# A change to a kernel

A Trainium2 kernel in raw Bass. Each change is traced through the code before it is run; then its result is given, and at the end why.

## The inputs

From the reference program:

~~~python
D_MODEL = 1024
BATCH = 1
SEQ = 256
DEPTH = 2
CTX_LEN = 256
GRID_W = 64
HEAD_DIM = 64
NA_WIDTH = D_MODEL // 2
NA_HEADS = NA_WIDTH // HEAD_DIM
NA_WIN_ROWS = 8
NA_WIN_COLS = 16
NA_QCB = 16
NA_KCB = 32
RW_WIDTH = D_MODEL // 4
RW_HEADS = RW_WIDTH // HEAD_DIM
RW_DECAY_RANK = 64
RW_A_RANK = 64
RW_GATE_RANK = 128
RW_LORA = RW_DECAY_RANK + RW_A_RANK + RW_GATE_RANK
RW_IN = 3 * RW_WIDTH + 2 * RW_LORA
RW_GN_EPS = 64e-5
CV_WIDTH = D_MODEL // 4
CV_CONV_LEN = 31
MIX_WIDTH = NA_WIDTH + RW_WIDTH + CV_WIDTH
IN_WIDTH = 3 * NA_WIDTH + RW_IN + 2 * CV_WIDTH
D_FF = 2816
N_EXPERTS = 8
TOP_K = 2
D_FF_EXPERT = 3584
MOE_BLOCK = 128
N_DENSE_LAYERS = (DEPTH + 1) // 2
N_MOE_LAYERS = DEPTH // 2
RMS_EPS = 1e-6
LN_EPS = 1e-5
D_MIX = D_MODEL
N_Q_HEADS = 8
N_KV_HEADS = 2
GQA_GROUP = N_Q_HEADS // N_KV_HEADS
ATTN_W = N_Q_HEADS * HEAD_DIM
KV_W = N_KV_HEADS * HEAD_DIM
N_SG_HEADS = 4
SG_W = N_SG_HEADS * HEAD_DIM
SG_CHUNK = 128
N_CONV_GROUPS = 4
CONV_K = 3
Q_BLOCK = 128
def setup_inputs(seed=0):
    out = dict(first_inputs(seed))
    for name, value in second_inputs(seed + 1).items():
        if name != "x":
            out[name + "_2"] = value
    return out
def setup_inputs(seed=0):
    import zlib
    import numpy as np
    out = dict(_drawn_inputs(seed))
    spreads = {}
    factors = {'norm1_g': 4.32,
     'na_rpb': 8.0,
     'rw_w2': 3.552,
     'rw_k_k': 3.847,
     'rw_k_a': 3.358,
     'rw_gn_g': 5.64,
     'rw_gn_b': 5.291,
     'cv_dw_b': 4.106,
     'cv_ln_g': 8.0,
     'cv_ln_b': 6.199,
     'norm1_g_2': 3.796,
     'q_norm_g_2': 86.993,
     'k_norm_g_2': 83.574,
     'sg_norm_g_2': 45.24,
     'norm2_g_2': 19.362,
     'norm2_g': 3.282,
     'sg_b_2': 4.489}
    for name, (base, spread) in spreads.items():
        noise = np.random.default_rng([zlib.crc32(name.encode()), seed]).standard_normal(out[name].shape)
        drawn = base * np.exp(spread * noise) if base else spread * noise
        out[name] = jnp.asarray(drawn.astype(out[name].dtype))
    for name, factor in factors.items():
        out[name] = (out[name] * factor).astype(out[name].dtype)
    return out
~~~

## The kernel

This version passes the check below. Parts that the changes do not touch are left out, as marked.

~~~python
from contextlib import ExitStack
import numpy as np
import concourse.bass as bass
from concourse import mybir
F32 = mybir.dt.float32
F32R = mybir.dt.float32r
ACT = mybir.ActivationFunctionType
ALU = mybir.AluOpType
AX = mybir.AxisListType
P = 128
D = 1024
KT = D // P
CTX, LAT = 256, 256
T = CTX + LAT
DH = 64
DEPTH = 2
NA_H, NA_W = 8, 512
RW_W, RW_IN = 256, 1280
CV_TAPS, CV_PAD = 31, 15
D_FF, D_FFE, N_EXP = 2816, 3584, 8
# ... lines 21 to 27 stand in the diff
NEG = -1.0e30
FF_UNITS, FFE_UNITS = D_FF // UNIT, D_FFE // UNIT
MOD_PARTS = 6 * D // UNIT
SG_CHUNK = 128
ARENA, OUT_AT, GLU_AT, ROOT_AT, PROBS_AT = 26784, 18592, 21536, 22048, 22680
CHUNKS = [list(range(NCH)), [3, 2, 1, 0, 7, 6, 5, 4]]
P1 = {}
_at = 0
for _name, _n in [("norm1_g", 8), ("norm2_g", 8), ("mod_b", 48), ("mu_prev", 10), ("mu_next", 10),
                  ("w0", 4), ("a0", 4), ("k_k", 2), ("k_a", 2), ("r_k", 2), ("gn_g", 2), ("gn_b", 2),
                  ("cv_b", 2), ("cv_g", 2), ("cv_beta", 2), ("cv_w", 2 * CV_TAPS), ("final_g", 8)]:
    P1[_name] = (_at, _at + _n)
    _at += _n
P1_COLS = _at
P2 = {}
_at = 0
for _name, _n in [("norm1_g", 8), ("norm2_g", 8), ("q_g", 1), ("k_g", 1), ("sg_g", 2), ("conv_w", 6),
                  ("ffn_w", 3 * 44)]:
    P2[_name] = (_at, _at + _n)
    _at += _n
P2_COLS = _at
CON = {}
_at = 0
for _name, _n in [("mean_d", 128), ("head_sum", 128), ("ident", 128), ("eye64", 64), ("mask_zr", 512),
                  ("mask_d", 256), ("mask_l", 256), ("mask_dt", 256), ("not_first", 512), ("swap", 128),
                  ("cos", 256), ("sin", 256), ("win", 64), ("out_win", 64), ("sel", 512),
                  ("eps", 8), ("iota", 8), ("mean_cv", 128), ("ones", 128),
                  ("before", 128), ("slot", 128), ("fold", 4)]:
    CON[_name] = (_at, _at + _n)
    _at += _n
CON_COLS = _at
EPS_RMS, EPS_LN, EPS_GN, EPS_KK = 0, 1, 2, 3
def constants():
# ... lines 61 to 82 left out
    axis, half, freq = f // 32, (f % 32) // 16, f % 16
# ... lines 84 to 88 left out
    put("sin", (np.sin(ang) * np.where(half == 0, -1.0, 1.0)[:, None]).astype(np.float32))
    partner = np.where(half == 0, p + 16, p - 16)
# ... lines 91 to 97 left out
    lo, _ = CON["eps"]
# ... lines 99 to 125 left out
def build(nc, parts, xt_in, ct_in, con_in, par1_in, par2_in, lora_in, gate2_in, router_in, bias_in,
# ... lines 127 to 202 left out
    def load_parts(sp, count):
        for _ in range(count):
# ... lines 205 to 207 left out
            sp.dma_start(slots[:, n % RING, :], parts[n - stream["skew"], :, :]).then_inc(loaded[n % RING].h, 16)
            stream["put"] += 1
    def load_looped(sp, trips):
        n0 = stream["put"]
        with sp.Fori(0, trips) as i:
            for j in range(RING):
                n = n0 + j
                sp.wait_ge(used.h, i * RING + (n - RING + 1))
                sp.dma_start(slots[:, n % RING, :], parts[bass.ds(i * RING + (n - stream["skew"]), 1), :, :]
# ... lines 217 to 240 left out
    AHEAD = 2
    class Ahead:
        def __init__(self, high, taken, split_here, shared=False, count=AHEAD):
            self.count = count
            self.high, self.first, self.here, self.shared = high, stream["got"] + taken, split_here, shared
        def split_high(self, act):
            for j in range(self.count):
                n = self.first + j
                act.wait_ge(loaded[n % RING].h, 16 * (n // RING + 1))
                if self.shared:
                    act.wait_ge(used.h, n - self.high.shape[1] + 1)
                act.activation(self.high[:, j, :], slots[:, n % RING, :], ACT.Copy).then_inc(w_high.h, w_high.one())
        def split_low(self, dve):
            for j in range(self.count):
                n = self.first + j
                dve.wait_ge(w_high.h, w_high.at(self.here + j + 1))
                dve.tensor_tensor(low_slots[:, n % RING, :], slots[:, n % RING, :], self.high[:, j, :].bitcast(F32),
                                  ALU.subtract).then_inc(w_low.h, w_low.one())
# ... lines 259 to 308 left out
    class Normed:
# ... lines 310 to 317 left out
            act.activation(root[:, 0:n], bank(MEAN)[:, 0:n], ACT.Sqrt, bias=eps(EPS_RMS)).then_inc(self.rooted.h, self.rooted.one())
        def invert(self, dve):
            r = root[:, self.cols[0] - self.stat.lo:self.cols[1] - self.stat.lo]
            dve.wait_ge(self.rooted.h, self.rooted.at(1))
            dve.reciprocal(r, r).then_inc(self.inverse.h, self.inverse.one())
            dve.wait_ge(self.inverse.h, self.inverse.at(self.nth + 1))
        def scale(self, dve, k, dst):
            for s in self.streams:
                c = slice(s * CTX, (s + 1) * CTX)
                r = slice(s * CTX - self.stat.lo, (s + 1) * CTX - self.stat.lo)
                ins = dve.scalar_tensor_tensor(dst[:, k, c], xT[:, k, c], self.gain(k, s), root[:, r], ALU.mult, ALU.mult)
            ins.then_inc(self.scaled.h, self.scaled.one())
        def high(self, act, k):
            act.wait_ge(self.scaled.h, self.scaled.at(KT * self.nth + k + 1))
            _, high, low = halves_of["h"]
            if self.shift:
                for s in self.streams:
                    c = slice(s * CTX, (s + 1) * CTX)
                    ins = act.activation(high[:, k, c], hT[:, k, c], ACT.Identity, bias=self.shift(k, s))
            else:
                c = slice(*self.cols)
                ins = act.activation(high[:, k, c], hT[:, k, c], ACT.Copy)
            ins.then_inc(t_high.h, t_high.one())
        def low(self, dve, k):
            dve.wait_ge(t_high.h, t_high.at(KT * self.nth + k + 1))
            _, high, low = halves_of["h"]
            if self.shift:
                for s in self.streams:
                    c = slice(s * CTX, (s + 1) * CTX)
                    ins = dve.scalar_tensor_tensor(low[:, k, c], hT[:, k, c], self.shift(k, s), high[:, k, c].bitcast(F32),
                                                   ALU.add, ALU.subtract)
            else:
# ... lines 350 to 358 stand in the diff
            if not self.inverted:
                self.invert(dve)
            for k in range(KT + 1):
                if k < KT:
                    self.scale(dve, k, hT)
                if k:
                    self.low(dve, k - 1)
    class Halved:
        def on_act(self, act):
            pass
        def on_dve(self, dve):
            pass
    class Modulation:
        def __init__(self, runs, early=()):
            self.runs = runs
            self.tiles = [(l, t) for l, lo, hi in runs for t in range(lo, hi)]
            self.n = len(self.tiles) // 2
            self.place = list(early) + [stream["got"] + j for j in range(self.n - len(early))]
            self.copied, self.turned, self.next = S("mod_row_copied"), S("mod_turned"), 0
            self.copied_before = self.copied.m
            self.rows = v3(mod_rows[:, :], 2)
            stream["got"] += self.n - len(early)
        def turn(self, pe, m):
            for j in range(2):
                at = 256 + 2 * (4 * m + j)
                o = bank(7)[:, at:at + 8].rearrange("p (w s) -> p w s", w=2)[:, :, 0:2]
                mm = pe.matmul(o, self.rows[:, m % 2, j * P:(j + 1) * P], C("fold"), start=True, stop=True)
            return mm
        def half(self, pe):
            m, quarter = divmod(self.next, 4)
            self.next += 1
            if 2 * m >= self.n:
                return
            if not quarter and m:
                pe.wait_ge(self.copied.h, self.copied_before + m)
                self.turn(pe, m - 1)
            w = [v3(take_part(pe, self.place[2 * m + i]), KT) for i in range(2)]
            c3 = v3(ct[:, :], KT)
            for j in range(4):
                k = 4 * (j % 2) + quarter
                mm = pe.matmul(bank(7)[32 * j:32 * j + 32, 0:UNIT], c3[:, k, :], w[j // 2][:, k, :],
                               start=quarter == 0, stop=quarter == 3, tile_position=(0, 32 * j))
            if quarter == 3:
                used.one(2)
                mm.then_inc(used.h, 2)
# ... lines 404 to 406 left out
        def copy(self, act, m):
            act.wait_ge(used.h, self.place[2 * m + 1] + 1)
            act.activation(self.rows[:, m % 2, :], bank(7)[:, 0:UNIT], ACT.Copy)\
                .then_inc(self.copied.h, self.copied.one())
# ... lines 411 to 430 left out
    def modulation(runs, ready, x_loaded, late, normed, next_high):
        mod, stat = Modulation(runs), normed.stat
        ahead = Ahead(next_high, 0, 0, count=1)
        @block.sync
        def _(sp):
            load_parts(sp, mod.n)
        @block.tensor
        def _(pe):
# ... lines 439 to 441 left out
            for _ in range(2 * mod.n):
                mod.half(pe)
            mod.last(pe)
        @block.scalar
        def _(act):
# ... lines 447 to 453 left out
            for m in range(mod.n // 2):
                mod.copy(act, m)
# ... lines 456 to 458 left out
        def _(dve):
# ... lines 460 to 471 left out
            mod.store(dve)
# ... lines 473 to 479 left out
    def project(tiles, tokens, which, high, after=None):
        ready, free = S("tile_ready"), {"act": S("tile_free_act"), "dve": S("tile_free_dve")}
        first = stream["got"]
        n_parts = tiles[-1]["part"] + 1
        closes = [t + 1 == len(tiles) or tiles[t + 1]["part"] != tiles[t]["part"] for t in range(len(tiles))]
        _, x_high, x_low = halves_of[which]
        depth, ahead = high.shape[1], stream["ahead"]
        @block.sync
        def _(sp):
            load_parts(sp, n_parts)
        @block.scalar
        def _(act):
            if not ahead:
                split_high(act, high, first, 0)
            tokens.on_act(act)
# ... lines 495 to 497 left out
        def _(dve):
            if not ahead:
                split_low(dve, high, first, 0)
            tokens.on_dve(dve)
            for m in range(max(ahead, 1), depth):
                split_low(dve, high, first + m, m)
        def next_high(act, t):
            m = tiles[t]["part"] + depth
            if closes[t] and m < n_parts:
                split_high(act, high, first + m, m)
        def next_low(dve, t):
            m = tiles[t]["part"] + depth
            if closes[t] and m < n_parts:
                split_low(dve, high, first + m, m)
        @block.tensor
        def _(pe):
            freed = {"act": 0, "dve": 0}
            def terms(t, k, wh, wl):
# ... lines 516 to 527 left out
                if k == KT - 1:
                    done = used if closes[t] else ready
                    mm.then_inc(done.h, done.one())
            opening = [t for t in range(len(tiles)) if tiles[t]["part"] == 0]
            wh, wl = (v3(w, KT) for w in take_split_part(pe, high, first, 0))
            for k in range(KT):
                if not isinstance(tokens, Halved):
# ... lines 535 to 537 left out
            part = 0
            for t in range(len(opening), len(tiles)):
                if tiles[t]["part"] != part:
                    part = tiles[t]["part"]
                    wh, wl = (v3(w, KT) for w in take_split_part(pe, high, first + part, part))
# ... lines 543 to 550 left out
        stream["got"] += n_parts
        def tile_done(t):
            if closes[t]:
                return used.h, first + tiles[t]["part"] + 1
            return ready.h, ready.at(sum(not c for c in closes[:t + 1]))
        return tile_done, free, next_high, next_low
    class Taps:
# ... lines 558 to 560 left out
        def some(self, dve, count):
            tap, acc = S("cv_tap"), self.acc
            for t in range(self.next, min(self.next + count, CV_TAPS)):
# ... lines 564 to 572 left out
            self.next = min(self.next + count, CV_TAPS)
    def out_project(cols, next_high_buf, n_parts=4):
        here = (0, cols[1] - cols[0])
        tiles = [dict(part=p, j=j, cols=here, owner="dve") for p in range(n_parts) for j in range(2)]
# ... lines 577 to 586 left out
        tile_done, free, next_high, next_low = project(tiles, Halved(), "mix",
                                                       Arena(12288).take_split(3 * PART, 3), after)
        lo, hi = cols
        ahead = Ahead(next_high_buf, 0, n_parts - stream["ahead"]) if next_high_buf is not None else None
        @block.scalar
        def _(act):
            stat.warm(act)
            for t in range(len(tiles)):
                next_high(act, t)
# ... lines 596 to 617 left out
        stream["ahead"] = AHEAD if ahead else 0
# ... lines 619 to 621 left out
    def feed_forward(kind, n_units, c0, residual, tokens, behind=None, stat=None, next_high=None, taps=None, last=False):
# ... lines 623 to 628 left out
        assert stream["ahead"] == AHEAD
        _, x_high, x_low = halves_of["h"]
        ahead = Ahead(next_high or high, 3 * n_units, 3 * n_units - AHEAD, next_high is None) if not last else None
# ... lines 632 to 663 left out
        def _(pe):
# ... lines 665 to 669 left out
            def opening():
                pe.wait_ge(ac.h, ac.at(1))
                two = [[v3(w, KT) for w in take_split_part(pe, high, B + m, m)] for m in range(2)]
                for k in range(KT):
                    if tokens:
# ... lines 675 to 726 left out
        def _(act):
# ... lines 728 to 755 left out
            def between(act):
                if behind:
                    behind.on_act(act)
# ... lines 759 to 761 left out
            if tokens:
                tokens.on_act(act)
# ... lines 764 to 773 left out
        def _(dve):
# ... lines 775 to 779 left out
            if tokens:
                tokens.on_dve(dve)
# ... lines 782 to 809 left out
                dve.tensor_tensor(hid_low[:, U % 2, :], hid[:, U % 2, :], hid_high[:, U % 2, :].bitcast(F32),
                                  ALU.subtract).then_inc(ac.h, ac.one(times))
                split(3 * U + 4, i, times)
            over_units(dve, body, 1, behind.on_dve if behind else None)
            if ahead:
                ahead.split_low(dve)
            for m in range(KT):
                if m == KT - 2:
                    dve.wait_ge(used.h, B + 3 * N)
                elif m % 2 == 0:
                    dve.wait_ge(y_done.h, y_done.at(m // 2 + 1))
                residual(dve, m, y(m)).then_inc(added.h, added.one())
        stream["got"] += 3 * N
        if stat:
            @block.gpsimd
            def _(pool):
                stat.fold(pool)
        end_phase()
        stream["ahead"] = AHEAD if ahead else 0
        return stat
    def wide_feed_forward(normed, residual, stat, next_high):
        n_units, n_hid = FF_UNITS, 2 * FF_UNITS
        n_parts, first_down = 2 * n_units + (2 * n_hid) // 4, 2 * n_units
        high = ff_high("silu")
        hid = [b for at, n in ((0, 8), (10240, 12), (20480, 2)) for b in
               [Arena(at + 512 * i).take(512) for i in range(n)]]
        hid_pair = lambda u: [Arena(at + 512 * (2 * u - t0)).take(1024) for at, t0, n in ((0, 0, 8), (10240, 8, 12), (20480, 20, 2))
                              if t0 <= 2 * u < t0 + n][0]
        sg = Arena(16384).take(1024)
        h_high, h_low = ([v3(arena_split[:, at:at + 1024], 2)[:, i, :] for at in ats for i in range(2)]
                         for ats in ((18432, 0), (19456, 1024)))
        half_at = lambda e: e % 4 if e >= n_ent - 4 else e % 2
        n_ent = 2 * n_hid
# ... lines 843 to 849 stand in the diff
        def entry_done(e):
            return (used.h, B + first_down + e // 4 + 1) if e % 4 == 3 else (ent.h, ent.at(e - e // 4 + 1))
        @block.sync
        def _(sp):
            load_parts(sp, n_parts)
        @block.tensor
        def _(pe):
            def take(m):
                return take_split_part(pe, high, B + m, m)
            def terms(o, wh, wl, j, k):
                for n, (w, x) in enumerate(((wh, x_high), (wh, x_low), (wl, x_high))):
                    mm = pe.matmul(o, w[:, k, j * P:(j + 1) * P], x[:, k, :], start=k == 0 and n == 0,
                                   stop=k == KT - 1 and n == 2)
                return mm
            two = [[v3(w, KT) for w in take(m)] for m in range(2)]
            for k in range(KT):
                pe.wait_ge(t_low.h, t_low.at(k + 1))
                for which in range(2):
                    for j in range(2):
                        mm = terms(unit_bank(0, 2 * which + j), *two[which], j, k)
                    if k == KT - 1:
                        mm.then_inc(used.h, used.one())
            for u in range(1, n_units):
                for which in range(2):
                    wh, wl = (v3(w, KT) for w in take(2 * u + which))
                    if u >= 2 and not which:
                        pe.wait_ge(hp.h, hp.at(u - 1))
                    for j in range(2):
                        for k in range(KT):
                            mm = terms(unit_bank(u, 2 * which + j), wh, wl, j, k)
                    mm.then_inc(used.h, used.one())
            def down(e, wh, wl, t):
# ... lines 882 to 901 left out
            wh, wl = (v3(w, 4) for w in take(n_parts - 1))
# ... lines 903 to 914 left out
        def _(act):
            def split(m):
                if m < n_parts:
# ... lines 918 to 923 left out
            normed.on_act(act)
# ... lines 925 to 952 left out
        def _(dve):
            def split(m):
                if m < n_parts:
# ... lines 956 to 988 left out
            for t in range(4):
                if t < 3:
                    dve.wait_ge(y_done.h, y_done.at(t + 1))
                else:
                    dve.wait_ge(used.h, B + n_parts)
                put(4 + t)
        stream["got"] += n_parts
# ... lines 996 to 1000 left out
    def recurrence(l, us, at, taps, mod, mod_done, mod_here):
# ... lines 1002 to 1051 left out
        def _(pe):
            def fill(quarters):
                for _ in range(quarters):
                    mod.half(pe)
# ... lines 1056 to 1087 left out
        def _(act):
# ... lines 1089 to 1117 left out
            mod.copy(act, mod_done)
            decays(0)
            decays(1)
            for m in (1, 2):
                if m < mod_here:
                    mod.copy(act, mod_done + m)
            act.wait_ge(V_.h, V_.at("k0"))
            key_scale(1)
            if mod_here > 3:
                mod.copy(act, mod_done + 3)
# ... lines 1128 to 1131 left out
            for m in range(4, mod_here):
                mod.copy(act, mod_done + m)
        @block.vector
        def _(dve):
# ... lines 1136 to 1171 left out
            def rows(d):
# ... lines 1173 to 1191 left out
            for d in range(2):
# ... lines 1193 to 1198 left out
                rows(d)
# ... lines 1200 to 1205 left out
        E = [take() for _ in range(2)]
# ... lines 1207 to 1250 left out
        _, x_high, x_low = halves_of["mix"]
        stream["ahead"] = 2
        rest = list(range(mod_done + mod_here, mod.n // 2))
# ... lines 1254 to 1256 left out
        def fill_pe(pe, g, name):
            if (g, name) in places:
                mod.half(pe)
            if (g, name) == (stored, "p1"):
                mod.last(pe)
        def fill_act(act, g, name):
            if (g, name) in places[3::4]:
                mod.copy(act, rest[places.index((g, name)) // 4])
        @block.tensor
        def _(pe):
# ... lines 1267 to 1289 left out
            def against_zr(keys, g, j):
                rows = 2 if seen(g) else 1
                for hp, d, q in items():
                    c, at = CHUNKS[d][2 * g + j], (2 * j + hp) * P
                    z_r = zr[:, q, c, 0:rows, :].rearrange("p w t -> p (w t)")
                    for h in hs:
                        mm = pe.matmul(bank(3 + d)[time_half(h, q), at:at + rows * CH], keys[h, q, c * CH:(c + 1) * CH], z_r[h],
# ... lines 1297 to 1606 left out
        def _(dve):
# ... lines 1608 to 1612 left out
            of_step = lambda x, j, rows: x.rearrange("p (j d hp) w t -> p j d hp (w t)", j=2, d=2)[:, j, :, :, 0:rows * CH]
# ... lines 1614 to 1616 left out
            def keys_out(g, j, rows):
                src = by_dir(3, 5).rearrange("p d (j hp x) -> p j d hp x", j=2, hp=2)[:, j, :, :, 0:rows * CH]
                mask = mzr.rearrange("p (d hp) w t -> p d hp (w t)", d=2)[:, :, :, 0:rows * CH]
                mult(of_step(KM[g % 2], j, rows), src, mask, f"km{j}_{g}")
# ... lines 1621 to 1624 left out
            def copy(o, a, name):
                dve.tensor_copy(o, a).then_inc(V_.h, V_.one(name))
# ... lines 1627 to 1642 left out
            for g in range(NG):
                s, rows, e = g - 1, 2 if seen(g) else 1, E[g % 2]
# ... lines 1645 to 1656 left out
                copy(D2, b8(1), f"d2_{g}")
                after(f"kb0_{g}")
                keys_out(g, 0, rows)
                taps.some(dve, 1)
                after(f"p2_{g}")
                copy(D4, b8(0), f"d4_{g}")
                add(e, b8(2), e, f"e2_{g}")
                after(f"kb1_{g}")
                keys_out(g, 1, rows)
# ... lines 1666 to 1677 left out
                copy(NTb, b8(0), f"nt_{g}")
# ... lines 1679 to 1686 left out
                if g == stored:
                    mod.store(dve)
# ... lines 1689 to 1727 left out
    def norm_project(l, sums, cols, gate, next_high_buf):
        Y, gg, bon = sums
        lo, hi = cols
        n, nb, n_parts = hi - lo, (hi - lo) // P, 4
# ... lines 1732 to 1739 left out
        _, x_high, x_low = halves_of["mix"]
        order, rows, late_rows = (0, 2, 1, 3), (0, 1, 2, 3, 6, 7, 4, 5), (6, 7, 4, 5)
# ... lines 1742 to 1744 left out
        ahead = Ahead(next_high_buf, n_parts, n_parts - 2) if next_high_buf is not None else None
# ... lines 1746 to 1752 left out
        def _(sp):
            load_parts(sp, n_parts)
        @block.tensor
        def _(pe):
# ... lines 1757 to 1771 left out
            def terms(t, k):
# ... lines 1773 to 1782 left out
                for i, (w, x) in enumerate(((wh, x_high), (wh, x_low), (wl, x_high))):
                    mm = pe.matmul(tile_bank(t)[:, 0:n], w[:, k, c], x[:, k, lo:hi], start=k == rows[0] and i == 0,
                                   stop=k == rows[-1] and i == 2)
                if k == rows[-1]:
# ... lines 1787 to 1809 left out
            for t in (4, 6, 5, 7):
                pe.wait_ge(V_.h, V_.at(f"g{t - 4}"))
                for k in rows[:6]:
# ... lines 1813 to 1823 left out
        stream["got"] += n_parts
# ... lines 1825 to 1927 left out
        stream["ahead"] = AHEAD if ahead else 0
        return stat
    def experts(l, normed):
# ... lines 1931 to 2095 left out
        def _(sp):
            sp.wait_ge(S("phase_met").h, 4 * phase["n"])
            sp.wait_ge(used.h, stream["put"])
            with sp.Fori(0, passes_of(sp)) as p:
                def load(n, i=None, wait_for=None):
                    if wait_for is not None:
                        sp.wait_ge(x_used.h, wait_for)
                    src = parts[base + n, :, :] if i is None else \
                        parts[bass.ds(i * RING + (base + n), 1), :, :].rearrange("a p n -> p (a n)")
# ... lines 2105 to 2126 left out
        def _(pe):
            with pe.Fori(0, passes_of(pe)) as p:
# ... lines 2129 to 2154 left out
                def down(U, n, i, times):
# ... lines 2156 to 2161 left out
                    for j in range(2):
                        for half in range(2):
                            for g, (h, w) in enumerate(((hid_high, wh), (hid_high, wl), (hid_low, wh))):
                                mm = pe.matmul(bank(4 + half), h[:, U % 2, j * P:(j + 1) * P],
                                               w[:, j, half * 512:(half + 1) * 512],
# ... lines 2167 to 2339 left out
            sp.wait_ge(S("phase_met").h, 4 * phase["n"])
    mixer_high = Arena(16384).take_split(HIGHS * PART, HIGHS)
    mixer_high = Arena(16384).take_split(HIGHS * PART, HIGHS)
    def first_mixers(l, tokens):
        ctx_out = l < DEPTH - 1
        first = 0 if ctx_out else CTX
        a = Arena()
        us = a.take(10 * T, 10)
        glu = Arena(GLU_AT).take(2 * 2 * (CTX + 2 * CV_PAD)).rearrange("p (i s t) -> p i s t", i=2, s=2)
        q, k, v = a.take(4 * T, 4), a.take(4 * T, 4), a.take(4 * T, 4)
        bias = a.take(2 * NA_H * LAT, 2 * NA_H)
        gate = a.take(2 * T, 2)
        assert a.at == 16384
        pairs = [(tile, CTX + t * P, [(CTX, T), (0, CTX)], [2, 3, 0, 1],
                  [bias[:, t * NA_H + 2 * tile + h, :] for h in range(2)], CTX) for tile in range(NA_H // 2) for t in range(2)]
        if ctx_out:
            pairs += [(tile, t * P, [(0, CTX)], [0, 1], None, 0) for tile in range(NA_H // 2) for t in range(2)]
        N = len(pairs)
        w = Arena(PROBS_AT)
        pr = w.take(4 * T).rearrange("p (r h k) -> p r h k", r=2, h=2)
        ptr = [w.take(4 * LAT, 4) for _ in range(2)]
        st = Arena(16384 + HIGHS * PART).take(2 * 6, 2)
        top, below, total = (lambda i: st[:, i % 2, 0:2]), (lambda i: st[:, i % 2, 2:4]), (lambda i: st[:, i % 2, 4:6])
        width = lambda i: len(pairs[i][3]) * P
        halves = [slice(0, DH), slice(DH, 2 * DH)]
        score_bank = lambda i, h: bank(2 * (i % 2) + h)
        turn_bank, value_bank = bank(4), bank(7)
        QKV, n_tiles, n_parts = 16, 30, 13
        part_of = [t // 2 for t in range(8)] + [4] * 4 + [5] * 4 + [6 + t // 2 for t in range(14)]
        full = lambda t: 4 <= t < 26
        owner = ["act"] * 16 + ["dve"] * 10 + ["act"] * 2 + ["dve"] * 2
        closes = [t + 1 == n_tiles or part_of[t + 1] != part_of[t] for t in range(n_tiles)]
        bank_no = [(0, 1, 2, 3, 5, 6)[t % 6] for t in range(QKV)] + [5 + t % 2 for t in range(QKV, n_tiles)]
# ... lines 2373 to 2382 stand in the diff
        out_slot = lambda g: 2 * g + 4
        direct = lambda g: out_slot(g) >= n_tiles - QKV
        ready, free = S("tile_ready"), {"act": S("tile_free_act"), "dve": S("tile_free_dve")}
        own_part, b_in, b_ok = S("shift_own"), S("bias_loaded"), S("bias_masked")
        s_ok, mm_ok, m_ok, e_ok, ri_ok, n_ok, t_ok, c_ok, o_ok, w_ok = (S(f"attn_{x}") for x in (
            "scores", "rowmax", "max", "exp", "inverse", "probs", "probs_turned", "turned_copied", "out", "out_copied"))
        biased = S("attn_biased")
        def tile_done(t):
            if closes[t]:
# ... lines 2392 to 2398 stand in the diff
        def _(sp):
            load_parts(sp, n_parts + 2 * early)
        @block.gpsimd
        def _(pool):
            pool.wait_ge(b_in.h, 16 * (l + 1))
            for h in range(2):
                bh = bias[:, h * NA_H:(h + 1) * NA_H, :].rearrange("p h (r c) -> p (h r) c", c=64)
                for i, (name, op) in enumerate((("win", ALU.mult), ("out_win", ALU.add))):
                    pool.wait_ge(b_ok.h, b_ok.at(2 * h + i))
                    m = C(name).rearrange("p (o k) -> p o k", o=1).broadcast_to((P, NA_H * 4, 64))
                    pool.tensor_tensor(bh, bh, m, op).then_inc(b_ok.h, b_ok.one())
        @block.tensor
        def _(pe):
            weights = {}
            def terms(t, kk):
                p = part_of[t]
                if p not in weights:
                    weights[p] = [v3(x, KT) for x in take_split_part(pe, high, place[p], p)]
                wh, wl = weights[p]
                b = bank(bank_no[t])
                if 8 <= t < 16:
                    c = slice((t % 4) * P, (t % 4 + 1) * P)
                    o = b[:, 0:UNIT]
                    operands = [(x[:, kk, c], y[:, kk, :]) for x, y in ((x_high, wh), (x_high, wl), (x_low, wh))]
                else:
                    lo = 0 if full(t) else first
                    c = slice((t % 2) * P, (t % 2 + 1) * P)
                    o = b[:, 0:T - lo]
                    operands = [(y[:, kk, c], x[:, kk, lo:T]) for y, x in ((wh, x_high), (wh, x_low), (wl, x_high))]
                for n, (left, right) in enumerate(operands):
                    mm = pe.matmul(o, left, right, start=kk == 0 and n == 0, stop=kk == KT - 1 and n == 2)
                if kk == KT - 1:
                    done = used if closes[t] else ready
                    mm.then_inc(done.h, done.one())
            def modulate(t):
                if pair_behind(t) is not None:
                    for _ in range(4):
                        mod.half(pe)
# ... lines 2437 to 2439 left out
                    pe.wait_ge(free[owner[before[-1]]].h, free[owner[before[-1]]].at(evictions(before[-1])))
                for kk in some:
                    terms(t, kk)
            def scores(i):
                tile_no, qc, kcols = pairs[i][0:3]
                if i == 0:
                    pe.wait_ge(free["act"].h, free["act"].at(QKV))
                if i >= 2:
                    pe.wait_ge(e_ok.h, e_ok.at(2 * (i - 1)))
                at = 0
                for lo, hi in kcols:
                    for h, hs in enumerate(halves):
                        mm = pe.matmul(score_bank(i, h)[:, at:at + hi - lo], q[hs, tile_no, qc:qc + P], k[hs, tile_no, lo:hi],
                                       start=True, stop=True)
                    at += hi - lo
                mm.then_inc(s_ok.h, s_ok.one())
            def turn(i, h):
                pe.wait_ge(n_ok.h, n_ok.at(2 * i + h + 1))
                if i or h:
                    pe.wait_ge(c_ok.h, c_ok.at(2 * i + h))
                for t in range(len(pairs[i][3])):
                    mm = pe.transpose(turn_bank[:, t * P:(t + 1) * P], pr[:, i % 2, h, t * P:(t + 1) * P], C("ident"))
                mm.then_inc(t_ok.h, t_ok.one())
            def values(g):
                tile_no, vt = pairs[2 * g][0], pairs[2 * g][3]
                pe.wait_ge(c_ok.h, c_ok.at(4 * (g + 1)))
                if g:
                    pe.wait_ge(w_ok.h, w_ok.at(g))
                else:
                    pe.wait_ge(mod.copied.h, mod.copied_before + early)
                for t, tv in enumerate(vt):
                    for h, hs in enumerate(halves):
                        vc = tile_no * P + h * DH
# ... lines 2473 to 2478 stand in the diff
                for t in range(2):
                    terms(t, kk)
            for t in range(2, QKV):
                tile(t)
                modulate(t)
            for i in range(n_slots):
                if i >= 4 and i % 2 == 0 and (i - 4) // 2 < N // 2:
                    values((i - 4) // 2)
                if i < N:
                    scores(i)
                if 2 <= i < N + 2:
                    turn(i - 2, 0)
                if QKV + i < n_tiles:
                    tile(QKV + i, range(KT // 2))
                if 2 <= i < N + 2:
                    turn(i - 2, 1)
                if QKV + i < n_tiles:
                    tile(QKV + i, range(KT // 2, KT))
                    modulate(QKV + i)
        @block.scalar
# ... lines 2499 to 2505 stand in the diff
            def tile_out(t):
                act.wait_ge(*tile_done(t))
                bk = bank(bank_no[t])
                if t < 4:
                    act.activation(q[:, t, first:T], bk[:, 0:T - first], ACT.Copy, scale=DH ** -0.5)\
                        .then_inc(free["act"].h, free["act"].one())
                elif t < 8:
                    act.activation(k[:, t - 4, :], bk, ACT.Copy).then_inc(free["act"].h, free["act"].one())
                elif t < 16:
                    p, tok = divmod(t - 8, 4)
                    act.activation(v[:, tok, p * UNIT:(p + 1) * UNIT], bk[:, 0:UNIT], ACT.Copy)\
                        .then_inc(free["act"].h, free["act"].one())
                elif t < 26:
                    act.activation(us[:, t - 16, :], bk, ACT.Copy, scale=scal[l][:, 32 + t - 16:33 + t - 16])\
                        .then_inc(own_part.h, own_part.one())
                elif t < 28:
                    act.activation(gate[:, t - 26, first:T], bk[:, 0:T - first], ACT.Sigmoid)\
                        .then_inc(free["act"].h, free["act"].one())
                m = part_of[t] + depth
                if closes[t] and m < n_parts:
                    split_part_high(act, m)
            def row_out(t):
                if pair_behind(t) is not None:
                    mod.copy(act, pair_behind(t))
            def exp(i):
                act.wait_ge(m_ok.h, m_ok.at(i + 1))
                if i >= 2:
                    act.wait_ge(t_ok.h, t_ok.at(2 * (i - 1)))
                for h in range(2):
                    act.activation(pr[:, i % 2, h, 0:width(i)], score_bank(i, h)[:, 0:width(i)], ACT.Exp,
                                   bias=below(i)[:, h:h + 1], scale=1.0, accum_out=total(i)[:, h:h + 1])\
                        .then_inc(e_ok.h, e_ok.one())
            def copy_turned(i, h):
# ... lines 2539 to 2544 left out
            def move(g):
                tile_no, oc = pairs[2 * g][0], pairs[2 * g][5]
                act.wait_ge(w_ok.h, w_ok.at(g + 1))
                act.wait_ge(used.h, place[n_parts - 1] + 1)
# ... lines 2549 to 2569 left out
        def _(dve):
            if not ahead:
                split_low(dve, high, place[0], 0)
            tokens.on_dve(dve)
            for m in range(max(ahead, 1), depth):
                split_low(dve, high, place[m], m)
# ... lines 2576 to 2579 left out
            def next_low(t):
                m = part_of[t] + depth
                if closes[t] and m < n_parts:
                    split_low(dve, high, place[m], m)
# ... lines 2584 to 2607 left out
            def copy_out(g):
                tile_no, oc = pairs[2 * g][0], pairs[2 * g][5]
                dve.wait_ge(o_ok.h, o_ok.at(g + 1))
                if direct(g):
                    dve.wait_ge(used.h, place[n_parts - 1] + 1)
# ... lines 2613 to 2649 left out
        def _(sp):
            load_parts(sp, mod.n - 2 * early)
        return recurrence(l, us, 10 * T, taps, mod, early, 6 if l == 0 else 5)
    second_high = Arena(12288).take_split(3 * PART, 3)
    def second_mixers(l, tokens, close):
# ... lines 2655 to 2667 left out
        high, ahead, depth = second_high, stream["ahead"], 3
        first, n_parts, n_tiles = stream["got"], 8, 17
        _, x_high, x_low = halves_of["h"]
        part_of = [0, 0, 1, 1, 2, 2, 2] + [3 + t // 2 for t in range(10)]
        closes = [t == n_tiles - 1 or part_of[t + 1] != part_of[t] for t in range(n_tiles)]
# ... lines 2673 to 2689 left out
        _, row_highs, row_lows = halves_of["mix"]
        next_part = first + n_parts
        def tile_done(t):
            if closes[t]:
                return used.h, first + part_of[t] + 1
            return ready.h, ready.at(sum(not c for c in closes[:t + 1]))
        @block.sync
        def _(sp):
            load_parts(sp, n_parts)
        @block.tensor
        def _(pe):
            weights = {}
            def terms(t, k):
                p = part_of[t]
# ... lines 2704 to 2716 left out
                if k == KT - 1:
                    done = used if closes[t] else ready
# ... lines 2719 to 2770 left out
            def scores(i):
# ... lines 2772 to 2775 left out
                for h, part in enumerate(hs):
                    mm = pe.matmul(score_bank(i, h)[:, 0:LAT], qk[part, j, t * P:(t + 1) * P], qk[part, 4, :], start=True, stop=True)
# ... lines 2778 to 2787 left out
            def values(g):
# ... lines 2789 to 2793 left out
                for t in range(2):
                    for h, part in enumerate(hs):
                        mm = pe.matmul(bank(5)[part, 0:LAT], v[:, t, h * DH:(h + 1) * DH], ptr[:, h, t, :], start=t == 0, stop=t == 1)
# ... lines 2797 to 2826 left out
        stream["got"] += n_parts
        @block.scalar
        def _(act):
            tokens.on_act(act)
# ... lines 2831 to 2834 left out
            def tile_out(t):
# ... lines 2836 to 2848 left out
                m = part_of[t] + depth
                if closes[t] and m < n_parts:
# ... lines 2851 to 2865 left out
            def row_high(*rows):
                for k in rows:
# ... lines 2868 to 2900 left out
        def _(dve):
            tokens.on_dve(dve)
# ... lines 2903 to 2906 left out
            def next_low(t):
                m = part_of[t] + depth
                if closes[t] and m < n_parts:
# ... lines 2910 to 2968 left out
            def row_low(*rows):
                for k in rows:
# ... lines 2971 to 2973 left out
            for i in range(N + 5):
# ... lines 2975 to 3009 left out
                if i == 11:
# ... lines 3011 to 3014 left out
                    dve.wait_ge(w_high.h, w_high.at(n_parts - ahead + 1))
# ... lines 3016 to 3049 left out
    def final_norm(next_high):
# ... lines 3051 to 3053 left out
        ahead = Ahead(next_high, 0, 0, count=1)
# ... lines 3055 to 3108 left out
    tokens = entry(0, stat)
    modulation([(0, 0, 16)], ready, x_loaded, late, tokens, mixer_high)
    for l in range(DEPTH):
        ctx_out = l < DEPTH - 1
        cols = (0, T) if ctx_out else (CTX, T)
        sums = first_mixers(l, tokens if l == 0 else entry(l, stat))
# ... lines 3115 to 3123 left out
    for l in range(DEPTH):
# ... lines 3125 to 3130 left out
        feed_forward("conv", FF_UNITS, CTX, gated(False, 1), normed, stat=stat, next_high=second_high if stat else None,
# ... lines 3132 to 3140 left out
def cols_of(w):
    n = w.shape[1] // UNIT
    return w.reshape(KT, P, n, UNIT).transpose(2, 1, 0, 3).reshape(n, P, PART)
def pairs_of(gate, up):
    n = gate.shape[1] // UNIT
    both = np.stack([gate.reshape(2, KT // 2, P, n, UNIT), up.reshape(2, KT // 2, P, n, UNIT)], 4)
    both = both.transpose(3, 0, 2, 1, 4, 5).reshape(n, 2, P, PART)
    return list(both[:, 0]), list(both[:, 1])
def rows_of(w):
    n = w.shape[0] // UNIT
    return w.reshape(n, 2, P, D).transpose(0, 2, 1, 3).reshape(n, P, PART)
def wide_parts(gate, up, down):
    n = down.shape[0] // P
    rows = down.reshape(n, P, 2, 512).transpose(2, 0, 1, 3).reshape(n // 2, 4, P, 512).transpose(0, 2, 1, 3)
    return [p for pair in zip(gate, up) for p in pair] + list(rows.reshape(n // 2, P, PART))
def ff_parts(gate, up, down):
    n = len(gate)
    out = [gate[0], up[0]]
    for u in range(1, n):
        out += [gate[u], up[u], down[u - 1]]
    return out + [down[n - 1]]
def columns(v):
    return np.asarray(v).reshape(-1, P).T
def kernel(**i):
    import concourse.bacc as bacc
    from concourse.bass_utils import run_bass_kernel_spmd as run
    i = {k: np.asarray(v) for k, v in i.items()}
    parts = []
    mod = [list(cols_of(w)) for w in i["mod_w"]]
    parts += mod[0][:8]
    for l in range(DEPTH):
        w = i["w_in"][l]
# ... lines 3173 to 3180 stand in the diff
            j = l // 2
            parts += wide_parts(cols_of(i["ffn_w_gate"][j]), cols_of(i["ffn_w_up"][j]), i["ffn_w_down"][j])
        else:
            j = l // 2
            pairs = [pairs_of(i["moe_w_gate"][j, e], i["moe_w_up"][j, e]) for e in range(N_EXP)]
            parts += ff_parts([p for e in range(N_EXP) for p in pairs[e][0]], [p for e in range(N_EXP) for p in pairs[e][1]],
                              [p for e in range(N_EXP) for p in rows_of(i["moe_w_down"][j, e])])
    for l in range(DEPTH):
        w = i["w_in_2"][l]
        heads = [h * DH + f for t in range(4) for h in (t, t + 4) for f in range(DH)]
        q, kv, su, sv, rest = w[:, :512][:, heads], w[:, 512:768], w[:, 768:1024], w[:, 1024:1280], w[:, 1280:]
        parts += list(cols_of(np.concatenate([q, kv, sv, su, rest], 1)))
        wo = i["w_out_2"][l]
        parts += list(cols_of(np.concatenate([wo[:512][heads], wo[512:]], 0)))
        up = i["ffn_w_up_2"][l]
        parts += ff_parts(cols_of(up[:, :D_FF]), cols_of(up[:, D_FF:]), rows_of(i["ffn_w_down_2"][l]))
    n_parts = len(parts)
    xt = np.concatenate([i["ctx"][0], i["x"][0]], 0).T.reshape(KT, P, T).transpose(1, 0, 2).reshape(P, KT * T)
    ct = np.zeros((P, KT, 32), np.float32)
    ct[:, :, 0:2] = np.stack([i["c_ctx"], i["c"][0]], 1).reshape(KT, P, 2).transpose(1, 0, 2)
    ct = ct.reshape(P, KT * 32)
    par1, par2, lora, gate2, bias = [], [], [], [], []
    qr, qc = np.arange(LAT) // 64, np.arange(LAT) % 64
    r_at = qr[None, :] - qr[:, None] + 7
    c_at = qc[None, :] - qc[:, None] + 15
    near = (c_at >= 0) & (c_at <= 30)
    for l in range(DEPTH):
        vec = dict(norm1_g="norm1_g", norm2_g="norm2_g", mod_b="mod_b", mu_prev="rw_mu_prev", mu_next="rw_mu_next",
                   w0="rw_w0", a0="rw_a0", k_k="rw_k_k", k_a="rw_k_a", r_k="rw_r_k", gn_g="rw_gn_g", gn_b="rw_gn_b",
                   cv_b="cv_dw_b", cv_g="cv_ln_g", cv_beta="cv_ln_b", cv_w="cv_dw_w")
        par1.append(np.concatenate([columns(i["final_g"] if n == "final_g" else i[vec[n]][l]) for n in P1], 1))
        q_g, k_g = (np.concatenate([i[n][l]] * 2) for n in ("q_norm_g_2", "k_norm_g_2"))
# ... lines 3213 to 3221 left out
    arrays = {
        "parts": np.stack(parts), "xt": xt, "ct": ct, "con": constants(), "par1": np.stack(par1), "par2": np.stack(par2),
# ... lines 3224 to 3232 left out
    assert build(nc, *args) == n_parts
    got = run(nc, [arrays], core_ids=[0]).results[0]["out"]
    return got.reshape(P, KT, LAT).transpose(2, 1, 0).reshape(1, LAT, D)
~~~

## The check

Each version is built for the chip and then run in the instruction-level simulator with its race detector on. The run must end, and the outputs must be finite and agree with the reference within bounds. A version can fail by a data race, a semaphore race, a deadlock, NaN or inf, wrong values, a read of memory that it has not written, or a refusal by the build. The simulator fills memory that was never written with NaN and refuses most reads of bytes that still belong to an earlier tile.

## Change 1, to the kernel above

~~~diff
--- before.py
+++ after.py
@@ -21,7 +21,7 @@
 UNIT = 256
 PART = KT * UNIT
 HIGHS = 2
-EARLY = (5, 3)
+EARLY, FRONT = (5, 3), (0, 2)
 RING = 6
 CH = 64
 NCH = T // CH
@@ -350,9 +350,11 @@
                 c = slice(*self.cols)
                 ins = dve.tensor_tensor(low[:, k, c], hT[:, k, c], high[:, k, c].bitcast(F32), ALU.subtract)
             ins.then_inc(t_low.h, t_low.one())
-        def on_act(self, act):
+        def on_act(self, act, behind_root=None):
             if not self.nth and not self.inverted:
                 self.take_root(act)
+            if behind_root:
+                behind_root(act)
             for k in range(KT):
                 self.high(act, k)
         def on_dve(self, dve):
@@ -843,7 +845,7 @@
         _, x_high, x_low = halves_of["h"]
         assert stream["ahead"] == AHEAD
         B = stream["got"]
-        ahead = Ahead(next_high, n_parts, n_parts - AHEAD, count=1)
+        ahead = Ahead(next_high, n_parts + 2 * FRONT[1], n_parts - AHEAD, count=1)
         si, hp, hh, hl, ent, y_done, added = (S(f"wide_{x}") for x in ("silu", "hidden", "hidden_high", "hidden_low", "entry",
                                                                        "sums", "residual"))
         unit_bank = lambda u, i: bank(4 * ((u + 1) % 2) + i)
@@ -2373,10 +2375,12 @@
         evictions = lambda t: sum(o == owner[t] for o in owner[:t + 1])
         first_part = stream["got"]
         early = EARLY[l]
-        place = [first_part + p + 2 * min(max(p - 1, 0), early) for p in range(n_parts)]
+        front = FRONT[l]
+        place = [first_part + 2 * front + p + 2 * min(max(p - 1, 0), early - front) for p in range(n_parts)]
         stream["got"] += n_parts + 2 * early
         mod = Modulation([(0, 16, 48), (1, 0, 16)] if l == 0 else [(1, 16, 48)],
-                         [place[m + 1] + 1 + j for m in range(early) for j in range(2)])
+                         [first_part + j for j in range(2 * front)] +
+                         [place[m + 1] + 1 + j for m in range(early - front) for j in range(2)])
         high, depth, ahead = mixer_high, HIGHS, stream["ahead"]
         _, x_high, x_low = halves_of["h"]
         n_slots = max(N + 3, n_tiles - QKV + 1)
@@ -2392,7 +2396,7 @@
                 return used.h, place[part_of[t]] + 1
             return ready.h, ready.at(sum(not c for c in closes[:t + 1]))
         def pair_behind(t):
-            return part_of[t] - 1 if closes[t] and 0 < part_of[t] <= early else None
+            return front + part_of[t] - 1 if closes[t] and 0 < part_of[t] <= early - front else None
         def split_part_high(act, m):
             split_high(act, high, place[m], m, freed=place[m - depth] + 1 if m >= depth else None)
         @block.sync
@@ -2473,6 +2477,8 @@
                         mm = pe.matmul(value_bank[hs, 0:LAT], v[:, tv, vc:vc + DH], ptr[h][:, t, :],
                                        start=t == 0, stop=t == len(vt) - 1)
                 mm.then_inc(o_ok.h, o_ok.one())
+            for _ in range(4 * front):
+                mod.half(pe)
             for kk in range(KT):
                 if tokens:
                     pe.wait_ge(t_low.h, t_low.at(kk + 1))
@@ -2499,7 +2505,10 @@
         def _(act):
             if not ahead:
                 split_part_high(act, 0)
-            tokens.on_act(act)
+            def copy_rows(act):
+                for m in range(front):
+                    mod.copy(act, m)
+            tokens.on_act(act, copy_rows)
             for m in range(max(ahead, 1), depth):
                 split_part_high(act, m)
             act.dma_start(bias, bias_in[l, :, :].rearrange("p (q k) -> p q k", k=LAT)).then_inc(b_in.h, 16)
@@ -3173,8 +3182,10 @@
         o_cv = 3 * NA_W + RW_IN
         own = list(cols_of(w[:, :o_cv])) + list(cols_of(w[:, o_cv + 256:])) + list(cols_of(w[:, o_cv:o_cv + 256]))
         rows = mod[0][8:] + mod[1][:8] if l == 0 else mod[1][8:]
+        parts += rows[:2 * FRONT[l]]
         for p, part in enumerate(own):
-            parts += [part] + (rows[2 * p - 2:2 * p] if 1 <= p <= EARLY[l] else [])
+            m = FRONT[l] + p - 1
+            parts += [part] + (rows[2 * m:2 * m + 2] if p and m < EARLY[l] else [])
         parts += rows[2 * EARLY[l]:]
         parts += list(cols_of(i["w_out"][l]))
         if l % 2 == 0:
~~~

### Trace

1. Hunks in order.
   - `EARLY, FRONT = (5, 3), (0, 2)`: a new constant. Layer 0 gets 0, layer 1 gets 2.
   - `Normed.on_act` gains `behind_root`, called between `take_root` and the `high` loop (ACT; bank MEAN, `root`).
   - `wide_feed_forward`: `Ahead` starts 2*2 = 4 parts later (`slots`, `low_slots`, `loaded`, `w_high`, `w_low`).
   - `first_mixers`: new `place` and new `Modulation` early list (part indices).
   - `pair_behind`: new row number and range.
   - PE: `4 * front` calls of `mod.half` before the opening (bank 7, `used`, `copied`).
   - ACT: `copy_rows` copies rows 0 and 1 (bank 7, `mod_rows`).
   - Host `kernel`: order of `parts`.

2. Layer 0 has front 0. `place[p] = first_part + p + 2*min(max(p-1,0), 5)` is the old formula. The added early list is `range(0)`, `pair_behind` is the old one, and `range(0)` adds no halves and no copies. In the host, `m = p - 1`, and `p and m < 5` means p from 1 to 5, giving `rows[2p-2:2p]`. Layer 0's mixers are unchanged, apart from the call `tokens.on_act(act, copy_rows)`, whose `copy_rows` does nothing.

3. Layer 1, device indices. Let F be `first_part`; early is 3, front is 2, n_parts is 13.
   - `place[0]=F+4`, `place[1]=F+5`, `place[2]=F+4+2+2=F+8`, `place[3]=F+9`, and so on to `place[12]=F+18`.
   - The early list is F..F+3, then `place[1]+1+j` = F+6, F+7.
   - `stream["got"] += 13 + 6` gives F+19, so F..F+18 are all covered once.
   - `Modulation([(1, 16, 48)])` has 32 tiles, so n = 16. The six early places leave ten at F+19 on, matching `load_parts(sp, mod.n - 2 * early)`.

4. Layer 1, host order. `rows[:4]` comes first, landing on F..F+3. For p=0, `p and ...` is false, so own[0] stands alone at F+4. For p=1, m=2 < 3 adds `rows[4:6]` at F+6 and F+7 after own[1] at F+5. For p=2, m=3 adds nothing, so own[2] is at F+8. `rows[6:]` supplies the last ten. Host and device agree, and the part count is the same, so `build(nc, *args) == n_parts` is undisturbed.

5. Does the `Ahead` in the wide feed-forward name the right part? `self.first = stream["got"] + taken` with `B = stream["got"]` gives B + n_parts + 4 = F+4, which is `place[0]`. Its count is 1, and `here = n_parts - AHEAD` is rightly unchanged because it counts splits rather than parts.

6. Can that split hang or overwrite live data? Part F+4 goes to slot (F+4)%6, the slot of F-2. By the SP pattern shown in `load_looped`, its load needs `used >= n - RING + 1 = F-1`; part F needed only F-5. So the split now waits for the down part F-2 (entries 36 to 39 of 44). A cycle needs ACT or DVE to owe PE something for entries up to 39 after the split. The positions of `ahead.split_high` and `ahead.split_low` here are left out. Even a split placed just before the last four entries would find its part loaded, since entries 36 to 39 come before those four. Only an earlier placement would hang, and no printed line shows one.

7. The same wait protects `low_slots[:, (F+4) % 6, :]`. DVE writes it after `w_high`, ACT raised that after `loaded`, and that load followed `used >= F-1`, which counts F-2 as consumed. The increment rides on a matmul, and the Trainium skill states that matmuls complete in program order. The destination `high[:, 0, :]` is the same as before and is written no earlier. Closed by this chain.

8. PE opening in layer 1: eight halves, m = 0 and 1.
   - m=0 uses F and F+1, whose loads need `used` at F-5 and F-4. `used` moves F → F+2 at quarter 3.
   - m=1, quarter 0: `pe.wait_ge(self.copied.h, self.copied_before + m)` needs one copy.
   - ACT's `copy(act, 0)` waits for `used >= place[1]+1 = F+2`, already given. PE then issues `turn(0)` and the quarters, and `used` becomes F+4.
   - `copy(act, 1)` waits for F+4 and is met.

   Do the copies depend on the tokens, or the halves on `t_low`? `half` waits only for parts and `copied`. ACT runs `take_root`, then the copies, then `high`; DVE's `scale` needs the root alone. No cycle forms.

9. The next trips. `take_split_part(..., place[0], 0)` finds F+4 already split. Tiles 0 and 1 raise `used` to F+5 = `place[0]+1`. `split_part_high(act, 1)` needs F+5 loaded, so `used >= F`. Tiles 2 and 3 close part 1 at F+6. `pair_behind(3) = 2+1-1 = 2`, so halves 8 to 11 are m=2 on F+6 and F+7; quarter 0 waits for two copies, both made. `used` becomes F+8, which is `place[2]`. For t=5, part 2 exceeds early - front = 1, giving None. The last part reaches F+19. Every `place[p]+1` equals the running count.

10. Part `place[2]=F+8` needs `used >= F+3`; after the halves the count is F+4. Part F+10 reuses F+4's slot only at `used >= F+5`, after tiles 0 and 1. The ring does not stall and nothing is overwritten early.

11. `mod_rows`: `rows[:, m % 2, :]`. `copy(2)` overwrites row 0's half after `used >= F+8`; `turn(0)` was issued before m=1 and precedes it on PE. `values(0)` still waits for `copied_before + early`, three copies (0, 1, 2). `recurrence` gets `early` = 3 and PE's `next` is 12, so row 3 is next on both sides.

12. Bank 7 is now written at the head of the phase. Two suspicions arise.
   - An earlier reader: the wide phase's last DVE residual may read bank 7. `end_phase` is not printed, but the `phase_met` count of 4 per phase points to a four-engine meeting.
   - ACT's `Sqrt` on `bank(MEAN)[:, 0:n]` may overlap PE's halves, and the Trainium skill says a PE write against a ScalarE read of one bank and quadrant is a collision. This needs MEAN = 7, and its number is left out. `modulation` holds turned results in bank 7 up to `mod.store` while preparing a normed stream, so sharing is unlikely. Printed lines do not settle it.

13. Operand legality: each half is the existing matmul at column tiles 32j with the existing `ct`, and each copy is the existing ACT evacuation. No new buffer, shape or engine appears. `start=quarter == 0` is never interleaved with a turn's group in bank 7, since `turn(m-1)` precedes quarter 0.

14. Forecast. Indices, counts and waits agree in both layers. The riskiest new accesses are the bank 7 halves beside the root read and the later `Ahead` part. The second is held by `act.wait_ge(loaded[n % RING].h, 16 * (n // RING + 1))`. Residual risk lies in unprinted bank numbers and split positions: a PSUM conflict or a hang. No fault follows from the printed lines, so a pass is expected.

Verdict before the run: it passes the check (chance of passing: 82 in 100).

### Result

The version passed the check.

## Why change 1 passed

A near version deadlocked:

~~~text
DeadlockException: Deadlock detected!
simulate(): machine quiescent with 33 timeline(s) still parked — deadlock:
  core 0 I-7281: parked on SemWait { wait: SyncWait { sync_type: semaphore, id: 118, ant_name: Some("x_squares_added"), wait_mode: sem_ge_imm, wait_value: Some(10), wait_reg: None }, receive_overhead_ns: 29 }
  core 0 I-7576: parked on SemWait { wait: SyncWait { sync_type: semaphore, id: 104, ant_name: Some("part_loaded_4"), wait_mode: sem_ge_imm, wait_value: Some(240), wait_reg: None }, receive_overhead_ns: 8 }
[cut]
~~~

From that version to this one:

~~~diff
--- before.py
+++ after.py
@@ -22,5 +22,5 @@
 PART = KT * UNIT
 HIGHS = 2
-EARLY, FRONT = (5, 3), (0, 3)
+EARLY, FRONT = (5, 3), (0, 2)
 RING = 6
 CH = 64
~~~

The riskiest place is the part that the wide feed-forward splits ahead: `ahead = Ahead(next_high, n_parts + 2 * FRONT[1], n_parts - AHEAD, count=1)`. It must be loadable before the next phase consumes anything.

Before that phase come 8 + 13 + 24 + 4 + 33 = 82 parts, so F, the first part of layer 1's mixers, is 82. With `FRONT` at `(0, 2)` the target is part 86. By the wait printed in `load_looped`, `used` must be at least `n - RING + 1` = 81. The wide phase consumes parts 49 to 81, so its own down parts meet that wait.

With 3 in place of 2 the target is part 88, whose load needs `used` at 83, that is part 82 consumed. Part 82 is a modulation part, which PE takes only in the next phase, and the meeting at `end_phase`, whose lines are not printed, presumably keeps PE out of that phase while ACT is held. The message fits: 88 % 6 = 4 and 16 * (88 // 6 + 1) = 240, the parked wait on `part_loaded_4`, likely ACT's in `split_high`. The `x_squares_added` wait is likely a consequence.

The rule comes from the code: a part split ahead may reuse only a slot whose part is consumed before that split can block the phase. Here F + 4 meets it and F + 6 does not.

On a chip. No chip run of this version is shown, and a pass in the simulator leaves that open.

The trace in hindsight. The forecast was right. Step 6 decided it: F-1 is 81 and F-2 is part 80, carrying entries 36 to 39, all within the wide phase. The counts in steps 3, 4, 8, 9 and 10 recount correctly. 

Step 6 rested on the unprinted position of `ahead.split_high`, and step 12 on the unprinted value of MEAN, on `end_phase` and on a guess that sharing is unlikely. The pass settles both doubts for the simulator only. The trace did not test how far the ahead part could move, which is where the near version stops.

To carry over. When parts are inserted before a prefetched part in a ring stream, compute the `used` count that its load needs and check that the phase issuing the prefetch can reach it without parts that only the next phase consumes.
